# A change to a kernel

A Trainium2 kernel in raw Bass. Each change is traced through the code before it is run; then its result is given, and at the end why.

## The inputs

From the reference program:

~~~python
D_MODEL = 2048
BATCH = 1
SEQ = 512
DEPTH = 1
GRID_W = 64
CTX_LEN = 256
MLA_HEADS = 8
MLA_NOPE = 128
MLA_ROPE = 64
MLA_QK_DIM = MLA_NOPE + MLA_ROPE
MLA_V = 128
MLA_Q_RANK = 512
MLA_KV_RANK = 256
NA_HEADS = 8
NA_HEAD_DIM = 128
NA_KH = 8
NA_KW = 16
MLA_OUT = MLA_HEADS * MLA_V
NA_WIDTH = NA_HEADS * NA_HEAD_DIM
MIX_WIDTH = MLA_OUT + NA_WIDTH
IN_MLA = MLA_Q_RANK + MLA_KV_RANK + MLA_ROPE
IN_WIDTH = IN_MLA + 3 * NA_WIDTH
N_EXPERTS = 16
EC_CAPACITY_FACTOR = 2
D_EXPERT = 1024
ROPE_THETA = 10000.0
EPS = 1e-6
Q_BLOCK = 128
N_MOD = 6
MLA_SCALE = MLA_QK_DIM ** -0.5
NA_SCALE = NA_HEAD_DIM ** -0.5
kernel_name = "hybrid_mla_natten_ec_moe_dit"
_drawn_inputs = setup_inputs
def setup_inputs(seed: int = 0) -> dict:
    key = jax.random.key(seed)
    ks = jax.random.split(key, 32)
    f32 = jnp.float32
    D = D_MODEL
    def nrm(k, shape, scale):
        return jax.random.normal(k, shape, f32) * scale
    def gain(k, shape):
        return 1.0 + 0.02 * jax.random.normal(k, shape, f32)
    return {
        "x": nrm(ks[0], (BATCH, SEQ, D), 1.0),
        "c": nrm(ks[1], (BATCH, D), 1.0),
        "ctx": nrm(ks[2], (BATCH, CTX_LEN, D), 1.0),
        "c_ctx": nrm(ks[3], (D,), 1.0),
        "w_mod": nrm(ks[4], (DEPTH, D, N_MOD * D), 0.5 * D ** -0.5),
        "b_mod": nrm(ks[5], (DEPTH, N_MOD * D), 0.01),
        "g_norm1": gain(ks[6], (DEPTH, D)),
        "w_in": nrm(ks[7], (DEPTH, D, IN_WIDTH), D ** -0.5),
        "g_qa": gain(ks[8], (DEPTH, MLA_Q_RANK)),
        "w_qb": nrm(ks[9], (DEPTH, MLA_Q_RANK, MLA_HEADS * MLA_QK_DIM), MLA_Q_RANK ** -0.5),
        "g_kva": gain(ks[10], (DEPTH, MLA_KV_RANK)),
        "w_kvb": nrm(ks[11], (DEPTH, MLA_KV_RANK, MLA_HEADS * (MLA_NOPE + MLA_V)), MLA_KV_RANK ** -0.5),
        "g_q_mla": gain(ks[12], (DEPTH, MLA_QK_DIM)),
        "g_k_mla": gain(ks[13], (DEPTH, MLA_QK_DIM)),
        "g_q_na": gain(ks[14], (DEPTH, NA_HEAD_DIM)),
        "g_k_na": gain(ks[15], (DEPTH, NA_HEAD_DIM)),
        "rpb_na": nrm(ks[16], (DEPTH, NA_HEADS, 2 * NA_KH - 1, 2 * NA_KW - 1), 0.1),
        "g_out_mla": gain(ks[17], (DEPTH, MLA_OUT)),
        "g_out_na": gain(ks[18], (DEPTH, NA_WIDTH)),
        "w_out": nrm(ks[19], (DEPTH, MIX_WIDTH, D), MIX_WIDTH ** -0.5),
        "g_norm2": gain(ks[20], (DEPTH, D)),
        "w_router": nrm(ks[21], (DEPTH, D, N_EXPERTS), D ** -0.5),
        "w_gate": nrm(ks[22], (DEPTH, N_EXPERTS, D, D_EXPERT), D ** -0.5),
        "w_up": nrm(ks[23], (DEPTH, N_EXPERTS, D, D_EXPERT), D ** -0.5),
        "w_down": nrm(ks[24], (DEPTH, N_EXPERTS, D_EXPERT, D), D_EXPERT ** -0.5),
    }
def setup_inputs(seed=0):
    import zlib
    import numpy as np
    out = dict(_drawn_inputs(seed))
    spreads = {}
    factors = {'b_mod': 3.359,
     'g_norm1': 8.0,
     'g_qa': 8.0,
     'g_kva': 8.0,
     'g_q_mla': 8.0,
     'g_k_mla': 8.0,
     'g_q_na': 8.0,
     'g_k_na': 8.0,
     'rpb_na': 8.0,
     'g_out_mla': 8.0,
     'g_out_na': 8.0,
     'g_norm2': 8.0}
    for name, (base, spread) in spreads.items():
        noise = np.random.default_rng([zlib.crc32(name.encode()), seed]).standard_normal(out[name].shape)
        drawn = base * np.exp(spread * noise) if base else spread * noise
        out[name] = __import__('jax').numpy.asarray(drawn.astype(out[name].dtype))
    for name, factor in factors.items():
        out[name] = (out[name] * factor).astype(out[name].dtype)
    return out
~~~

## The kernel

This version passes the check below. Parts that the changes do not touch are left out, as marked.

~~~python
from contextlib import ExitStack
import numpy as np
import concourse.bass as bass
from concourse import mybir
F32 = mybir.dt.float32
F32R = mybir.dt.float32r
U32 = mybir.dt.uint32
ALU = mybir.AluOpType
ACT = mybir.ActivationFunctionType
AX = mybir.AxisListType
P = 128
D = 2048
KD = D // P
SEQ = 512
CTX = 256
TOK = SEQ + CTX
LT = SEQ // P
AT = TOK // P
GRID_W = 64
ROWS = SEQ // GRID_W
HEADS = 8
NOPE = 128
ROPE = 64
# ... lines 24 to 27 left out
NA_D = 128
# ... lines 29 to 32 left out
N_EXP = 16
F_EXP = 1024
CAP = 2 * SEQ // N_EXP
# ... lines 36 to 38 left out
NB = 512
MODB = D // NB
# ... lines 41 to 47 stand in the diff
SLOT_AT = [4, 5, 0, 2, 6, 7, 1, 3]
HALF = D // 2
# ... lines 50 to 59 left out
W_KV = 4
W_NA = 8
# ... lines 62 to 103 left out
def mod_schedule():
    total = sum(slot_time(s) for s in range(MOD_FIRST, MOD_LAST))
    done, at, plan = 0, 0.0, {}
    for s in range(MOD_FIRST, MOD_LAST):
# ... lines 108 to 110 left out
        done = upto
# ... lines 112 to 170 left out
def out_plan():
    plan, rows = [], 0
    for n in range(8 * LT):
        plan.append(("project", n // LT, n % LT))
        for lag, kind in ((1, "x1_turn"), (2, "route")):
            if n >= lag and (n - lag) // LT % 2 and n - lag < 8 * LT - LT:
                plan.append((kind, (n - lag) // LT // 2, (n - lag) % LT))
        if n >= 7 * LT:
            before = n % LT - 1
            plan += [("x1_turn", MODB - 1, before)] * (before >= 0) + [("project_on", n // LT, n % LT)]
            plan += [("route", MODB - 1, before), ("soft", 0, before)] * (before >= 0) + [("project_end", n // LT, n % LT)]
    nb = MODB - 1
# ... lines 183 to 187 left out
    def take(self, at, *dims):
        at = int(at)
        n = int(np.prod(dims))
        flat = self.tensor[:, at:at + n]
        if len(dims) == 1:
            return flat
        names = "abc"[:len(dims)]
        sizes = dict(zip(names[1:], dims[1:]))
        return flat.rearrange(f"p ({' '.join(names)}) -> p {' '.join(names)}", **sizes)
def build_layer(nc, t, out):
    ctx = ExitStack()
    with ctx:
        def sb(name, shape, dt=F32):
            return ctx.enter_context(nc.sbuf_tensor(name, shape, dt))
        def ps(name, shape):
            return ctx.enter_context(nc.psum_tensor(name, shape, F32))
        def sem(name):
            return ctx.enter_context(nc.semaphore(name))
# ... lines 206 to 211 left out
        K = 256
        arena = Arena(sb("arena", [P, 194 * K]))
        arena_at = nc.sbuf_base - 4 * 194 * K
        def own(name, at, *dims, dt=F32R):
            return nc.alloc_sbuf_tensor_at(name, [P, *dims], dt, offset=arena_at + 4 * int(at))[:]
# ... lines 217 to 267 left out
        gate1_b = arena.take(128 * K, D)
        gated = [arena.take((136 + 2 * i) * K, NB) for i in range(2)]
# ... lines 270 to 283 stand in the diff
        cst = sb("cst", [P, CONSTS])
        def const(name, *dims):
            at, n = CONST_AT[name]
            flat = cst[:, at:at + n]
            return flat if len(dims) < 2 else flat.rearrange("p (a b) -> p a b", b=dims[1])
        ident, sel = const("ident"), const("sel")
        cos2, sin2 = const("cos2", LT, ROPE), const("sin2", LT, ROPE)
# ... lines 291 to 301 stand in the diff
        mul2 = sb("mul2", [P, KD])
        shift2 = modcol2[:, 0:KD]
        halves = sb("halves", [P, 8])
# ... lines 305 to 308 left out
        st = sb("st", [P, 128])
        rope_t = sb("rope_t", [P, 2, ROPE])
        kpe_eps = sb("kpe_eps", [P, AT])
# ... lines 312 to 323 stand in the diff
        b_ss, b_ms, b_rstd = st[:, 18:22], st[:, 22:24], st[:, 24:26]
        n_ss, n_ms, n_rs = (st[:, a:a + 8] for a in (26, 34, 42))
        q_ss, q_ms, q_rs = (st[:, a:a + 8] for a in (50, 58, 66))
        k_ss, k_ms, k_rs = (st[:, a:a + 2] for a in (74, 76, 78))
        mx, mx2, nmx = st[:, 80:82], st[:, 82:84], st[:, 84:86]
        lsum, rinv = st[:, 86:90], st[:, 90:94]
# ... lines 330 to 336 stand in the diff
        TM = ps("TM", [P, 1024])
        TN = ps("TN", [P, 512])
        MJ = ps("MJ", [P, 512])
        TR = ps("TR", [P, 512])
# ... lines 341 to 343 left out
        MODBANK, RSTD_BANK = (POOL6[4], POOL6[5]), POOL6[3]
        AFF = [POOL6[2], POOL6[3]]
        M_JUNK = MJ[:, 256:256 + QK]
# ... lines 347 to 353 stand in the diff
        ma_in = [sem(f"ma_in{i}") for i in range(MOD_RING)]
        ma_used, ma_sum, ma_col, ma_free = (sem(n) for n in ("ma_used", "ma_sum", "ma_col", "ma_free"))
# ... lines 356 to 380 left out
        xr_in, gate1_in, router_in = sem("xr_in"), sem("gate1_in"), sem("router_in")
        y_full, y_free, x1_add = sem("y_full"), sem("y_free"), sem("x1_add")
# ... lines 383 to 402 stand in the diff
            elif w == 3:
                eng.wait_ge(acc_full, LT)
# ... lines 405 to 409 left out
        def mod_piece(block, kq):
            return t["w_mod"][block, kq].rearrange("p (k n) -> p k n", n=NB)
# ... lines 412 to 417 stand in the diff
        @block.sync
        def _(sp):
            def load_w(w):
                if w >= 3:
                    wait_used(sp, w - 3)
                if w < W_KV:
                    src = t["w_qa"][w]
                elif w < W_NA:
                    src = t["w_kv"][w - W_KV]
                else:
                    src = t["w_na"][(w - W_NA) // 4, (w - W_NA) % 4]
                n = src.shape[1]
                sp.dma_start(w_raw[w % 3][:, 0:n], src).then_inc(wr_in[w % 3], 16)
# ... lines 431 to 442 left out
            def load_mod(m):
# ... lines 444 to 446 left out
                if mod_is_row(mb) and kq == 0:
                    if mb == 0:
                        sp.wait_ge(zeroed, 2)
                    else:
                        before = mb - 1 if mod_is_row(mb - 1) else MODB - 1
# ... lines 452 to 458 left out
            def load_na(g):
                s, a = na_in[g % 2], g % 2
                cols = slice(g * NA_D, (g + 1) * NA_D)
# ... lines 462 to 506 left out
            sp.wait_ge(modrow_out, 16 * 2 * MODB)
            sp.dma_start(gate1_b[:], modrow_d[0:1, :].partition_broadcast(P)).then_inc(gate1_in, 16)
            sp.wait_ge(m_rope, LT * HEADS)
            sp.dma_start(w_router, t["w_router"].rearrange("p (k e) -> p k e", e=N_EXP)).then_inc(router_in, 16)
            sp.dma_start(tri, t["tri"]).then_inc(router_in, 16)
# ... lines 512 to 542 stand in the diff
                n = 4 * pos + kq
                if kq == 0 and pos >= 2:
# ... lines 545 to 559 left out
            def three_passes(dst, k, tile, w, j, n, first, last):
                rows = slice(tile * P, (tile + 1) * P)
                cols = slice(j * n, (j + 1) * n)
# ... lines 563 to 565 left out
            def qa_step(k):
# ... lines 567 to 574 left out
                    if k == KD - 1:
                        mm.then_inc(acc_full, 1)
# ... lines 577 to 583 stand in the diff
            pe.matmul(TR[:, 0:CTX], ones[:], sqsum[:, SEQ:TOK], start=True, stop=True).then_inc(ss_step, 1)
# ... lines 585 to 592 left out
            for tile in range(AT):
                pe.wait_ge(diag_set, tile + 1)
                dst = RSTD_BANK[:, tile * P:(tile + 1) * P] if tile < LT else TR[:, (tile - LT) * P:(tile - LT + 1) * P]
                pe.matmul(dst, ones[:], diag[tile % 2], start=True, stop=True).then_inc(rb_full, 1)
# ... lines 597 to 617 left out
            def turn(n):
# ... lines 619 to 621 left out
                if n < LT:
                    src = [norm_q[n % 2][:, i * P:(i + 1) * P] for i in range(4)]
                elif n < Q_ACC:
                    src = [norm_kv[n % 2][:, i * P:(i + 1) * P] for i in range(2)]
                else:
                    src = [na_nrm[n % 2][:, i, :] for i in range(4)]
# ... lines 628 to 671 left out
            for s in range(S_FROM, S_TO):
                if 0 <= s < len(SLOTS):
# ... lines 674 to 677 left out
                    if w % 4 == 0 and n >= 6:
                        before = n - 6
# ... lines 680 to 766 left out
            def project(p, tile, steps):
# ... lines 768 to 773 left out
                cols = slice(tile * P, (tile + 1) * P)
# ... lines 775 to 794 left out
            def route(nb, tile):
# ... lines 796 to 849 left out
            def gather(pair, q):
# ... lines 851 to 859 stand in the diff
                for i in range(4):
                    k = 4 * q + i
                    for tile in range(LT):
                        mm = pe.matmul(dst[:, i * P:(i + 1) * P], x1[:, tile, k * P:(k + 1) * P], member[:, tile, :],
                                       start=(tile == 0), stop=(tile == LT - 1))
                mm.then_inc(xt2_full, 1)
# ... lines 866 to 881 stand in the diff
                    for e in range(2):
                        mm = pe.matmul(GU[b][64 * e:64 * e + CAP, :], xsT[:, k, 64 * e:64 * e + CAP],
                                       w[:, 2 * (b // 2) + e, (b % 2) * NB:(b % 2 + 1) * NB],
                                       start=(k == 0), stop=(k == KD - 1))
                mm.then_inc(moe_used, 1)
            def turn_act(pair):
                pe.wait_ge(act_done, 2 * (pair + 1))
# ... lines 889 to 894 stand in the diff
                                          act[:, f * P:(f + 1) * P], ident[:])
                    mm.then_inc(at2_full, 1)
            def down(pair, i):
# ... lines 898 to 905 stand in the diff
                        for e in range(2):
                            mm = pe.matmul(GU[2 * (i // 4) + b][64 * e:64 * e + CAP, :], actT[:, f, 64 * e:64 * e + CAP],
                                           w[:, 2 * j + e, b * NB:(b + 1) * NB], start=(f == 0), stop=(f == KF - 1))
                mm.then_inc(moe_used, 1)
            for pair in range(PAIRS):
                more = pair + 1 < PAIRS
                for k in range(KD):
                    if pair == 0 and k in (0, 2, 6, 10):
# ... lines 914 to 919 stand in the diff
                    gather(pair + 1, 0)
                turn_act(pair)
                if more:
                    gather(pair + 1, 1)
                for i in range(KF):
# ... lines 925 to 932 stand in the diff
            sc.dma_start(cst[:], t["consts"]).then_inc(const_in, 16)
            sc.wait_ge(c_in, 16)
            sc.activation(cexp[:], ccol[:], ACT.Exp, scale=-1.0).then_inc(c_exp, 1)
# ... lines 936 to 983 left out
            def turned(n):
# ... lines 985 to 994 left out
                else:
# ... lines 996 to 1001 left out
                    gain, dst = (gqn, qT_d) if b < 2 else (gkn, kT_d)
# ... lines 1003 to 1064 left out
            def take_out(h, u):
                n, tile, group = UNITS * h + u, u // 2, u % 2
                one = rinv[:, n % 4:n % 4 + 1]
# ... lines 1068 to 1102 left out
            def take_x1(nb, tile):
# ... lines 1104 to 1107 left out
                sc.copy(x1T[r % 2], TR[:].rearrange("p (a b) -> p a b", b=P)).then_inc(xt_free, 1)
                if r:
                    sc.wait_ge(e_sqd, r)
                sc.activation(junk_d, x1[:, tile, nb * NB:(nb + 1) * NB], ACT.Square,
# ... lines 1112 to 1118 stand in the diff
                if kind == "project" and tile == 0 and 1 <= a < 2 * MODB - 1:
                    for c in range(SPLITS):
                        high_w_out(a + 1, c)
                elif kind == "x1_turn":
# ... lines 1123 to 1143 stand in the diff
            po.memset(halves[:], -0.5).then_inc(half_set, 1)
            po.memset(csil[:], 0.0).then_inc(zeroed, 1)
            po.memset(brow[:], 0.0).then_inc(zeroed, 1)
            po.wait_ge(half_set, 2)
            def root(ms, out_ap, done, n=1):
                po.tensor_tensor(out_ap, ms, halves[:, 0:n], ALU.pow).then_inc(done, 1)
            po.wait_ge(ss_step, 4)
            root(x_ms, x_rstd, ss_step, AT)
            def rotate(dst, rows, tile, scratch, done, n0):
                half = ROPE // 2
                po.tensor_tensor(scratch[:, 0, :], rows, cos2[:, tile, :], ALU.mult).then_inc(done, 1)
                po.tensor_tensor(scratch[:, 1, 0:half], rows[:, half:ROPE], sin2[:, tile, 0:half], ALU.mult).then_inc(done, 1)
                po.tensor_tensor(scratch[:, 1, half:ROPE], rows[:, 0:half], sin2[:, tile, half:ROPE], ALU.mult).then_inc(done, 1)
                po.wait_ge(done, n0 + 3)
                return po.tensor_tensor(dst, scratch[:, 0, :], scratch[:, 1, :], ALU.add)
            def roots(n):
# ... lines 1160 to 1162 left out
                one = slice(n % 2, n % 2 + 1)
# ... lines 1164 to 1183 left out
            def root_prep(g, i):
                m = PREP * g + i
                po.wait_ge(mj_squared, m + 1)
                if i < LT:
                    one = slice(4 * (g % 2) + i, 4 * (g % 2) + i + 1)
# ... lines 1189 to 1199 left out
                else:
                    one = slice(i % 2, i % 2 + 1)
                    if g or i >= LT + 2:
                        po.wait_ge(m_nrmd, AT * g + max(i - LT - 1, 0))
                    po.tensor_scalar(k_ms[:, one], k_ss[:, one], 1.0 / QK, kpe_eps[:, i - LT:i - LT + 1], ALU.mult, ALU.add).then_inc(m_msd, 1)
                    po.wait_ge(m_msd, m + 1)
                    root(k_ms[:, one], k_rs[:, one], m_rsd)
            def pads(a):
                po.memset(na_kT[a][:, 0:HALO], 0.0).then_inc(pads_set, 1)
                po.memset(na_kT[a][:, HALO + SEQ:NA_KEYS], 0.0).then_inc(pads_set, 1)
# ... lines 1210 to 1212 left out
                po.memset(na_v[a][HALO:P, SEQ // P, :], 0.0).then_inc(pads_set, 1)
                po.wait_ge(pads_set, PADS * a + 4)
                po.memset(m_q2T[a][ROPE:P, :], 0.0).then_inc(pads_set, 1)
# ... lines 1216 to 1222 stand in the diff
                    roots(n)
                n = acc_at(s, ROTATE_LAG)
# ... lines 1225 to 1239 left out
            po.tensor_scalar(g_ms, g_ss, 1.0 / (HEADS * VD), EPS, ALU.mult, ALU.add).then_inc(g_msd, 1)
            po.wait_ge(g_msd, 1)
            root(g_ms, g_rs, g_rsd, 2 * LT)
            for tile in range(LT):
                one = slice(tile, tile + 1)
                po.wait_ge(e_sumd, tile + 1)
# ... lines 1246 to 1280 stand in the diff
                    ve.wait_ge(x_add, k - 1)
                ve.tensor_tensor(sqsum, sqsum, sq[k % 2], ALU.add).then_inc(x_add, 1)
# ... lines 1283 to 1287 left out
            def mod_columns(pos):
                b = MOD_ORDER[pos]
                ve.wait_ge(ma_col, pos + 1)
                ve.tensor_tensor(modcol[:, 4 * b:4 * b + 4, :], MJ[:, 0:8].rearrange("p (a b) -> p a b", b=2),
                                 bcol[:, 4 * b:4 * b + 4].unsqueeze(2).broadcast_to([P, 4, 2]), ALU.add).then_inc(ma_free, 1)
            ve.wait_ge(ss_step, 1)
            ve.tensor_copy(rowsum[0:1, 0:SEQ], RSTD_BANK[0:1, :])
            ve.tensor_copy(rowsum[0:1, SEQ:TOK], TR[0:1, 0:CTX]).then_inc(ss_step, 1)
# ... lines 1296 to 1338 left out
            def normed(n):
                one = slice(n % 2, n % 2 + 1)
# ... lines 1341 to 1358 left out
            def mod_op(j):
                mb, k = j // KD, j % KD
                acc, c = modacc[mb % 2], csil[:, k, 0:1]
# ... lines 1362 to 1453 left out
            def take_turned(h, u):
                n = UNITS * h + u
                ve.wait_ge(exp_done, n + 1)
                one = slice(n % 4, n % 4 + 1)
# ... lines 1458 to 1467 left out
            def low_out(h, u):
                n, tile = UNITS * h + u, u // 2
                k, cols = (u % 2) * HEADS + h, slice(tile * P, (tile + 1) * P)
# ... lines 1471 to 1503 left out
            def residual(p, tile):
                n, group, nb = LT * p + tile, p % 2, p // 2
                cols = slice(nb * NB, (nb + 1) * NB)
# ... lines 1507 to 1512 left out
                if n >= LT:
                    ve.wait_ge(x1_add, n - LT + 1)
                ve.tensor_tensor(x1[:, tile, cols], x1[:, tile, cols], gated[n % 2], ALU.add).then_inc(x1_add, 1)
            def take_logits(nb, tile):
                r = LT * nb + tile
                ve.wait_ge(lg_part, r + 1)
                if nb == 0:
                    ve.tensor_copy(logits[:, tile, :], MJ[:, 0:N_EXP]).then_inc(lg_take, 1)
                else:
                    ve.wait_ge(lg_take, r - LT + 1)
                    ve.tensor_tensor(logits[:, tile, :], logits[:, tile, :], MJ[:, 0:N_EXP], ALU.add).then_inc(lg_take, 1)
            def soft(tile):
# ... lines 1525 to 1538 stand in the diff
                ve.tensor_scalar(p, p, r_inv[:, one], None, ALU.mult).then_inc(lg_aff, 1)
            def take_aff(tile):
                n = P // ROWS
                ve.wait_ge(at_full, tile + 1)
                dst = affT[0:N_EXP, :].rearrange("e (r c) -> e c r", c=GRID_W)[:, n * tile:n * tile + n, :]
                ve.tensor_copy(dst, AFF[tile % 2][0:N_EXP, 0:P].rearrange("e (c r) -> e c r", r=ROWS)).then_inc(at_free, 1)
            def square_sum(tile):
                ve.wait_ge(e_sqd, LT * (MODB - 1) + tile + 1)
                ve.tensor_reduce(e_sum[:, tile:tile + 1], e_ss[:, tile, :], AX.X, ALU.add).then_inc(e_sumd, 1)
            for kind, a, tile in OUT_PLAN:
                if kind == ("project" if a < 2 * MODB - 1 else "project_end"):
                    residual(a, tile)
                    if (a, tile) == (1, 0):
                        ve.wait_ge(lb_full, 1)
                        ve.tensor_copy(lbrow[:], MJ[0:1, 128:128 + N_EXP]).then_inc(lb_set, 1)
# ... lines 1554 to 1572 left out
            for r in range(CAP // 8):
                eight = slice(8 * r, 8 * r + 8)
                if r:
                    ve.wait_ge(top_step, 2 * r)
                ve.max(topv[:, eight], scores_e).then_inc(top_step, 1)
                ve.wait_ge(top_step, 2 * r + 1)
                ve.match_replace(scores_e, topv[:, eight], scores_e, -1.0).then_inc(top_step, 1)
            ve.wait_ge(top_step, 2 * CAP // 8)
# ... lines 1581 to 1583 left out
            ve.tensor_copy(picked_t[:], SN[:, 0:LT * N_EXP].rearrange("p (a b) -> p a b", b=N_EXP)).then_inc(pk_set, 1)
            ve.wait_ge(slot_full, 1)
            ve.wait_ge(pk_set, 1)
            ve.tensor_tensor(slot_t[:], TN[:, 0:LT * N_EXP].rearrange("p (a b) -> p a b", b=N_EXP), picked_t[:],
                             ALU.mult).then_inc(slot_set, 1)
            ve.wait_ge(slot_set, 1)
# ... lines 1590 to 1595 stand in the diff
                                 ALU.is_equal).then_inc(member_set, 1)
            def take_xsT(pair, q):
                ve.wait_ge(xt2_full, 4 * pair + q + 1)
                src = (TR, MJ)[q % 2]
                for i in range(4):
                    k = 4 * q + i
# ... lines 1602 to 1633 stand in the diff
                    ve.wait_ge(silu_done, 2 * pair + b + 1)
                    cols = slice(b * NB, (b + 1) * NB)
                    ve.tensor_tensor(act[:, cols], TM[:, cols], act[:, cols], ALU.mult).then_inc(act_done, 1)
                for q in range(2):
                    ve.wait_ge(at2_full, 2 * pair + q + 1)
                    ve.tensor_copy(actT[:, 4 * q:4 * q + 4, :], (SN, TN)[q][:].rearrange("p (a b) -> p a b", b=P)).then_inc(at2_free, 1)
                if more:
                    for q in range(3):
# ... lines 1642 to 1659 stand in the diff
    CONST_AT[_name] = (sum(n for _, n in CONST_SIZES[:len(CONST_AT)]), _n)
COLUMN_ORDER = np.arange(SEQ).reshape(ROWS, GRID_W).T.reshape(-1)
def shape_constants():
# ... lines 1663 to 1668 left out
    def by_tile(a):
        return np.ascontiguousarray(a.reshape(LT, P, ROPE).transpose(1, 0, 2)).reshape(P, LT * ROPE)
    return {
        "ident": np.eye(P, dtype=np.float32),
# ... lines 1673 to 1679 stand in the diff
    return np.asarray(v).reshape(-1, P).T
# ... lines 1681 to 1696 left out
def laid_out(inputs):
# ... lines 1698 to 1702 left out
    consts = shape_constants() | {
        "g1": columns(g["g_norm1"]), "g2": columns(g["g_norm2"]), "gqa": columns(g["g_qa"]), "gkva": columns(g["g_kva"]),
        "gq_b": np.tile(g["g_q_mla"], (P, 1)), "gkt_b": np.tile(g["g_k_mla"][NOPE:], (P, 1)),
# ... lines 1706 to 1741 left out
~~~

## The check

Each version is built for the chip and then run in the instruction-level simulator with its race detector on. The run must end, and the outputs must be finite and agree with the reference within bounds. A version can fail by a data race, a semaphore race, a deadlock, NaN or inf, wrong values, a read of memory that it has not written, or a refusal by the build. The simulator fills memory that was never written with NaN and refuses most reads of bytes that still belong to an earlier tile. The race detector takes semaphore waits and drains, with what follows from them, as order. Queue order serves between TensorE's matmuls and transposes, except in the row-tile case below; on another engine it does not order a compute instruction's write after an earlier compute instruction's read, whatever the distance. It also counts as data races, when nothing orders them, two engines on one PSUM bank and 32-partition quadrant, reads included; two matmuls from different row tiles of one tiling mode into one bank and quadrant; and two Pool instructions in which different Q7 cores both read or both write the same 16 partitions, the cores being counted from each operand's start partition. A wait on an engine's compute instruction covers its earlier compute instructions. Most reads of SBUF or PSUM bytes last written under another tensor's name are refused, padding included.

## Change 1, to the kernel above

~~~diff
--- before.py
+++ after.py
@@ -41,7 +41,8 @@
 NEG = -3.0e38
 KF = F_EXP // P
 PAIRS = N_EXP // 2
-RING = 8
+PRE = 8
+RING = 6
 PIECES = KD + KF
 KV_N = IN_MLA - Q_RANK
 QKV_N = Q_RANK // P * QK + KV_RANK // P * (NOPE + VD)
@@ -270,14 +271,16 @@
         x1T = [arena.take((140 + 2 * i) * K, 4, P) for i in range(2)]
         junk_d = arena.take(144 * K, NB)
         x1 = arena.take(160 * K, LT, D)
-        moe_w = [arena.take(16 * s * K, 4, F_EXP) for s in range(RING)]
-        moe_wd = [arena.take(16 * s * K, 4, HALF) for s in range(RING)]
-        moe_row = [arena.take(16 * s * K, 2 * D) for s in range(RING)]
+        moe_w = [arena.take(16 * s * K, 4, F_EXP) for s in SLOT_AT]
+        moe_wd = [arena.take(16 * s * K, 4, HALF) for s in SLOT_AT]
+        moe_row = [arena.take(16 * s * K, 2 * D) for s in SLOT_AT]
+        acc = [arena.take((16 * SLOT_AT[RING + i // 2] + 8 * (i % 2)) * K, D) for i in range(LT)]
         gate2_b = arena.take(128 * K, D)
         act = arena.take(136 * K, F_EXP)
         actT = arena.take(140 * K, KF, P)
         xsT = arena.take(144 * K, KD, P)
-        y_sb = arena.take(152 * K, D)
+        y_sb = arena.take(152 * K, HALF)
+        y_lo, y_hi = own("y_lo", 152 * K, HALF), own("y_hi", 156 * K, HALF)
         member = arena.take(192 * K, LT, P)
         picked = arena.take(156 * K, SEQ)[0:N_EXP]
         tri = arena.take(159 * K, P)
@@ -291,11 +294,12 @@
         g1, g2, gqa, gkva, gq_b, gkt_b = (const(n) for n in ("g1", "g2", "gqa", "gkva", "gq_b", "gkt_b"))
         gk_nope, gqn, gkn, gout = (const(n) for n in ("gk_nope", "gqn", "gkn", "gout"))
         bcol, bcol2 = const("bcol"), const("bcol2")
-        slot_no, token_no = const("slot_no"), const("token_no")
+        slot_no = const("slot_no")
         ones = sb("ones", [P, P])
         ccol = sb("ccol", [P, 2, KD])
         cexp = sb("cexp", [P, 2, KD])
         csil = sb("csil", [P, KD, 32])
+        memberT = nc.alloc_sbuf_tensor_at("memberT", [P, SEQ], F32R, offset=nc.sbuf_base - 4 * KD * 32)[:]
         modcol = sb("modcol", [P, 2 * KD, 2])
         mul1 = sb("mul1", [P, KD, 2])
         modcol2 = sb("modcol2", [P, 2 * KD])
@@ -312,12 +316,11 @@
         lbrow = sb("lbrow", [1, N_EXP])
         lbias = sb("lbias", [P, N_EXP])
         logits = sb("logits", [P, LT, N_EXP])
-        probs_r = sb("probs_r", [P, LT, N_EXP + 1])
+        probs_r = sb("probs_r", [P, LT, N_EXP])
         picked_t = logits
         slot_t = rope_t[:, 0, :].rearrange("p (a b) -> p a b", b=N_EXP)
         affT = brow
         topv = arena.take(158 * K, CAP)[0:N_EXP]
-        idx_even, idx_odd = (st[0:CAP, a:a + 3].bitcast(U32) for a in (20, 23))
         g_now = st[:, 26:28]
         x_ms, x_rstd = st[:, 0:AT], st[:, 6:6 + AT]
         qa_ss, qa_ms, qa_rstd = (st[:, a:a + 2] for a in (12, 14, 16))
@@ -330,7 +333,7 @@
         g_ss, g_ms, g_rs = (st[:, a:a + 8] for a in (94, 102, 110))
         o_ss = sb("o_ss", [P, UNITS, HEADS])
         e_ss = sb("e_ss", [P, LT, MODB])
-        e_sum, e_ms, e_rs = (st[:, a:a + 4] for a in (0, 4, 8))
+        e_sum, e_ms, e_rs, e_inv = (st[:, a:a + 4] for a in (0, 4, 8, 20))
         r_mx, r_nmx, r_sum, r_inv = (st[:, a:a + 2] for a in (12, 14, 16, 18))
         SM = ps("SM", [P, 1024])
         SN = ps("SN", [P, 512])
@@ -347,7 +350,7 @@
         O = (TM[:, 768:768 + VD], TN[:, 0:VD])
         OT = (TM[:, 896:896 + P], TN[:, P:2 * P])
         c_in, const_in, zeroed, half_set = (sem(n) for n in ("c_in", "const_in", "zeroed", "half_set"))
-        c_exp, c_rec, c_sil = sem("c_exp"), sem("c_rec"), sem("c_sil")
+        c_exp, c_step = sem("c_exp"), sem("c_step")
         tok_in = [sem(f"tok_in{i}") for i in range(4)]
         x_sq, x_add, ss_step, diag_set, rb_full, rb_copied = (
             sem(n) for n in ("x_sq", "x_add", "ss_step", "diag_set", "rb_full", "rb_copied"))
@@ -383,20 +386,21 @@
         mul2_set, route_set, lb_full, lb_set = sem("mul2_set"), sem("route_set"), sem("lb_full"), sem("lb_set")
         xt_full, xt_free, lg_part, lg_take = sem("xt_full"), sem("xt_free"), sem("lg_part"), sem("lg_take")
         e_sqd, e_sumd, e_msd, e_rsd = (sem(n) for n in ("e_sqd", "e_sumd", "e_msd", "e_rsd"))
-        lg_set, lg_mx, lg_nm, lg_exp, lg_rec, lg_aff, at_full, at_free = (
-            sem(n) for n in ("lg_set", "lg_mx", "lg_nm", "lg_exp", "lg_rec", "lg_aff", "at_full", "at_free"))
-        x1_out = sem("x1_out")
-        x1_last = sem("x1_last")
-        top_step, tokens_set, x1_scaled = sem("top_step"), sem("tokens_set"), sem("x1_scaled")
+        lg_step, lg_exp, lg_rec, lg_aff, at_full, at_free = (
+            sem(n) for n in ("lg_step", "lg_exp", "lg_rec", "lg_aff", "at_full", "at_free"))
+        out_done = sem("out_done")
+        top_step, x1_scaled = sem("top_step"), sem("x1_scaled")
         picked_set, pk_full, pk_set, slot_full, slot_set = (
             sem(n) for n in ("picked_set", "pk_full", "pk_set", "slot_full", "slot_set"))
         member_set, ix_full = sem("member_set"), sem("ix_full")
-        moe_in = [sem(f"moe_in{i}") for i in range(RING)]
+        moe_in = [sem(f"moe_in{i}") for i in range(PRE)]
         moe_used = sem("moe_used")
         gate2_in, pay_set = sem("gate2_in"), sem("pay_set")
         xt2_full, xt2_free = sem("xt2_full"), sem("xt2_free")
-        silu_done, act_done, at2_full, at2_free, y_done, sc_out = (
-            sem(n) for n in ("silu_done", "act_done", "at2_full", "at2_free", "y_done", "sc_out"))
+        silu_done, act_done, at2_full, at2_free, y_done = (
+            sem(n) for n in ("silu_done", "act_done", "at2_full", "at2_free", "y_done"))
+        y_high, y_low, mt_full, mt_set, add_full, acc_done = (
+            sem(n) for n in ("y_high", "y_low", "mt_full", "mt_set", "add_full", "acc_done"))
         def wait_used(eng, w):
             if w >= W_KV and w % 4 == 3:
                 eng.wait_ge(acc_full, first_acc(w) + tiles_of(w))
@@ -412,6 +416,10 @@
         def by_tokens(d, tile, cols):
             n = P // ROWS
             return d.rearrange("(r c) n -> c r n", c=GRID_W)[n * tile:n * tile + n, :, cols]
+        def moe_slot(n):
+            return n if n < PRE else (n - PRE) % RING
+        def moe_count(n):
+            return 16 if n < PRE else 16 * ((n - PRE) // RING + 2)
         def moe_piece(pair, i):
             return t["w_gate_up"][pair, i] if i < KD else t["w_down"][pair, i - KD]
         block = ctx.enter_context(nc.Block())
@@ -512,31 +520,28 @@
             sp.wait_ge(ot_full, UNITS * HEADS)
             sp.wait_ge(o_free, UNITS * HEADS)
             sp.dma_start(x1[:], t["tokens"].rearrange("(t p) n -> p t n", p=P)).then_inc(xr_in, 16)
-            def store_x1(tile, cols):
-                sp.dma_start(by_tokens(out[0], tile, cols), x1[:, tile, cols]).then_inc(x1_out, 16)
-            def moe_load(pair, i, n_slot):
-                sp.dma_start(moe_row[SLOT_AT[n_slot]], moe_piece(pair, i)).then_inc(moe_in[n_slot], 16)
+            def moe_load(n):
+                sp.dma_start(moe_row[moe_slot(n)], moe_piece(n // PIECES, n % PIECES)).then_inc(moe_in[moe_slot(n)], 16)
             for p in range(2, 2 * MODB):
                 sp.wait_ge(y_full, LT * (p - 1))
                 load_w_out(p)
-                if p >= 3 and p % 2:
-                    nb = p // 2 - 1
-                    sp.wait_ge(x1_add, LT * (2 * nb + 2))
-                    for tile in range(LT):
-                        store_x1(tile, slice(nb * NB, (nb + 1) * NB))
             sp.wait_ge(y_full, LT * (2 * MODB - 1))
             for n in range(4):
-                moe_load(0, n, n)
+                moe_load(n)
             sp.wait_ge(y_free, LT * 2 * MODB)
-            for n in range(4, 8):
-                moe_load(0, n, n)
+            for n in range(4, PRE):
+                moe_load(n)
             sp.dma_start(gate2_b[:], modrow_d[1:2, :].partition_broadcast(P)).then_inc(gate2_in, 16)
-            for n in range(RING, PAIRS * PIECES):
-                sp.wait_ge(moe_used, n - RING + 1)
-                moe_load(n // PIECES, n % PIECES, n % RING)
-            sp.wait_ge(sc_out, 32 * PAIRS + 32)
-            sp.wait_ge(x1_out, 16 * X1_STORES)
-            sp.wait_ge(x1_last, 16)
+            for n in range(PRE, PAIRS * PIECES):
+                before = n - PRE if n < PRE + RING else n - RING
+                sp.wait_ge(moe_used, before + 1)
+                moe_load(n)
+            for half in range(2):
+                cols = slice(half * HALF, (half + 1) * HALF)
+                for tile in range(LT):
+                    sp.wait_ge(acc_done, 16 * (PAIRS - 1) + 8 * half + 2 * tile + 2)
+                    sp.dma_start(by_tokens(out[0], tile, cols), acc[tile][:, cols]).then_inc(out_done, 16)
+            sp.wait_ge(out_done, 16 * 2 * LT)
         @block.tensor
         def _(pe):
             def mod_quarter(pos, kq):
@@ -577,7 +582,7 @@
                 if j == 3 and kq < 3:
                     mm.then_inc(w_used, 1)
             pe.wait_ge(half_set, 2)
-            pe.wait_ge(c_sil, 1)
+            pe.wait_ge(c_step, 3)
             pe.wait_ge(const_in, 16)
             pe.wait_ge(x_add, KD - 1)
             pe.matmul(RSTD_BANK, ones[:], sqsum[:, 0:SEQ], start=True, stop=True)
@@ -851,9 +856,11 @@
                 if q == 0:
                     pe.wait_ge(member_set, pair + 1)
                     if pair:
-                        pe.wait_ge(pay_set, 4 * pair)
+                        pe.wait_ge(pay_set, 2 * pair)
                     else:
                         pe.wait_ge(x1_scaled, LT)
+                if q == 1 and pair:
+                    pe.wait_ge(mt_set, pair)
                 if 4 * pair + q >= 2:
                     pe.wait_ge(xt2_free, 16 * pair + 4 * (q - 1))
                 dst = (TR, MJ)[q % 2]
@@ -866,16 +873,30 @@
             def rows_of(pair):
                 pe.wait_ge(xt2_free, KD * (pair + 1))
                 for tile in range(LT):
-                    pe.matmul(TR[:, 0:N_EXP + 1], member[:, tile, :], probs_r[:, tile, :], start=(tile == 0), stop=(tile == LT - 1))
+                    mm = pe.matmul(TR[:, 0:N_EXP], member[:, tile, :], probs_r[:, tile, :], start=(tile == 0), stop=(tile == LT - 1))
+                mm.then_inc(ix_full, 1)
+            def turn_member(pair):
+                pe.wait_ge(xt2_free, KD * (pair + 1))
                 for tile in range(LT):
-                    mm = pe.matmul(TR[0:CAP, 32:33 + N_EXP], member[:, tile, 64:64 + CAP], probs_r[:, tile, :],
-                                   start=(tile == 0), stop=(tile == LT - 1))
-                mm.then_inc(ix_full, 1)
+                    mm = pe.transpose(MJ[:, tile * P:(tile + 1) * P], member[:, tile, :], ident[:])
+                mm.then_inc(mt_full, 1)
+            def spread(pair, half, lo, hi):
+                if lo == 0 and half == 0:
+                    pe.wait_ge(mt_set, pair + 1)
+                for o in range(lo, hi):
+                    tile, b = o // 2, o % 2
+                    m = 16 * pair + 8 * half + o
+                    pe.wait_ge(y_low, 4 * pair + 2 * half + b + 1)
+                    if m >= 2:
+                        pe.wait_ge(acc_done, m - 1)
+                    rows, cols = memberT[:, tile * P:(tile + 1) * P], slice(b * NB, (b + 1) * NB)
+                    pe.matmul((SN, TN)[b][:], rows, y_hi[:, cols], start=True, stop=False)
+                    pe.matmul((SN, TN)[b][:], rows, y_lo[:, cols], start=False, stop=True).then_inc(add_full, 1)
             GU = [SM[:, 0:512], SM[:, 512:1024], TM[:, 0:512], TM[:, 512:1024]]
             def gate_up(pair, k):
                 n = PIECES * pair + k
-                pe.wait_ge(moe_in[n % RING], 16 * (n // RING + 1))
-                w = moe_w[SLOT_AT[n % RING]]
+                pe.wait_ge(moe_in[moe_slot(n)], moe_count(n))
+                w = moe_w[moe_slot(n)]
                 for b in range(4):
                     if pair and k == 0 and b % 2 == 0:
                         pe.wait_ge(y_done, 4 * pair - 2 + b)
@@ -889,6 +910,7 @@
                 for q in range(2):
                     if pair:
                         pe.wait_ge(at2_free, 2 * pair)
+                        pe.wait_ge(acc_done, 16 * pair)
                     for i in range(4):
                         f = 4 * q + i
                         mm = pe.transpose(SN[:, i * P:(i + 1) * P] if q == 0 else TN[:, i * P:(i + 1) * P],
@@ -898,8 +920,8 @@
                 n = PIECES * pair + KD + i
                 if i == 0:
                     pe.wait_ge(at2_free, 2 * pair + 2)
-                pe.wait_ge(moe_in[n % RING], 16 * (n // RING + 1))
-                w = moe_wd[SLOT_AT[n % RING]]
+                pe.wait_ge(moe_in[moe_slot(n)], moe_count(n))
+                w = moe_wd[moe_slot(n)]
                 for j in range(2):
                     f = 2 * (i % 4) + j
                     for b in range(2):
@@ -914,6 +936,10 @@
                         gather(0, (k + 2) // 4)
                     pe.wait_ge(xt2_free, KD * pair + k + 1)
                     gate_up(pair, k)
+                    if pair and 1 <= k <= 4:
+                        spread(pair - 1, 1, 2 * k - 2, 2 * k)
+                    if k == 12:
+                        turn_member(pair)
                 if pair == 0:
                     rows_of(0)
                 if more:
@@ -925,8 +951,11 @@
                     down(pair, i)
                     if more and i in (1, 3):
                         gather(pair + 1, 2 + i // 2)
-                    if more and i == 5:
+                    if more and i == 4:
                         rows_of(pair + 1)
+                    if i in (4, 5, 6):
+                        spread(pair, 0, (0, 2, 5)[i - 4], (2, 5, 8)[i - 4])
+            spread(PAIRS - 1, 1, 0, 8)
         @block.scalar
         def _(sc):
             sc.dma_start(ccol[:], t["c_col"].rearrange("p (a b) -> p a b", b=KD)).then_inc(c_in, 16)
@@ -1112,7 +1141,7 @@
                               accum_out=e_ss[:, tile, nb:nb + 1]).then_inc(e_sqd, 1)
             def router_exp(tile):
                 one = slice(tile % 2, tile % 2 + 1)
-                sc.wait_ge(lg_nm, tile + 1)
+                sc.wait_ge(lg_step, 3 * tile + 3)
                 sc.activation(probs_r[:, tile, 0:N_EXP], logits[:, tile, :], ACT.Exp, bias=r_nmx[:, one],
                               accum_out=r_sum[:, one]).then_inc(lg_exp, 1)
             for kind, a, tile in OUT_PLAN:
@@ -1123,21 +1152,26 @@
                     take_x1(a, tile)
                 elif kind == "soft":
                     router_exp(tile)
-                if (kind, a) == ("route", MODB - 1):
-                    sc.wait_ge(x1_add, LT * (2 * MODB - 1) + tile + 1)
-                    sc.dma_start(by_tokens(out[0], tile, slice(D - NB, D)), x1[:, tile, D - NB:D]).then_inc(x1_last if tile == LT - 1 else x1_out, 16)
-            sc.wait_ge(x1_out, 16 * X1_STORES)
             for tile in range(LT):
-                sc.wait_ge(e_rsd, tile + 1)
-                if tile == LT - 1:
-                    sc.wait_ge(x1_last, 16)
+                sc.wait_ge(e_rsd, 2 * tile + 1)
                 sc.activation(x1[:, tile, :], x1[:, tile, :], ACT.Copy, scale=e_rs[:, tile:tile + 1]).then_inc(x1_scaled, 1)
+            def high_rows(pair, half):
+                for b in range(2):
+                    cols = slice(b * NB, (b + 1) * NB)
+                    sc.wait_ge(y_done, 4 * pair + 2 * half + b + 1)
+                    sc.copy(y_hi[:, cols], y_sb[:, cols]).then_inc(y_high, 1)
             for pair in range(PAIRS):
+                if pair:
+                    high_rows(pair - 1, 1)
+                sc.wait_ge(mt_full, pair + 1)
+                sc.copy(memberT, MJ[:]).then_inc(mt_set, 1)
                 sc.wait_ge(moe_used, PIECES * pair + KD)
                 if pair:
                     sc.wait_ge(at2_full, 2 * pair)
                 for b in range(2):
                     sc.activation(act[:, b * NB:(b + 1) * NB], SM[:, b * NB:(b + 1) * NB], ACT.Silu).then_inc(silu_done, 1)
+                high_rows(pair, 0)
+            high_rows(PAIRS - 1, 1)
         @block.gpsimd
         def _(po):
             po.memset(ones[:], 1.0).then_inc(half_set, 1)
@@ -1216,7 +1250,6 @@
                 po.memset(m_k2T[a][ROPE:P, :], 0.0).then_inc(pads_set, 1)
                 po.wait_ge(pads_set, PADS * a + 6)
             po.wait_ge(const_in, 16)
-            po.tensor_copy(probs_r[:, :, N_EXP], token_no).then_inc(tokens_set, 1)
             for s in range(S_FROM, S_TO):
                 n = acc_at(s, 1)
                 if n is not None and n < V_ACC:
@@ -1246,35 +1279,17 @@
                 po.tensor_scalar(e_ms[:, one], e_sum[:, one], 1.0 / D, EPS, ALU.mult, ALU.add).then_inc(e_msd, 1)
                 po.wait_ge(e_msd, tile + 1)
                 root(e_ms[:, one], e_rs[:, one], e_rsd)
-            def scatter(dst, odd, a, cols, done):
-                idx = (idx_even, idx_odd)[odd]
-                po.indirect_dma_start(dst, bass.IndirectOffsetOnAxis(ap=idx[:, a:a + 1], axis=0),
-                                      y_sb[64 * odd:64 * odd + CAP, cols], None, compute_op=ALU.add).then_inc(sc_out, 16)
-                po.wait_ge(sc_out, 16 * done)
-            po.wait_ge(x1_out, 16 * X1_STORES)
-            po.wait_ge(x1_last, 16)
-            for pair in range(PAIRS):
-                if pair + 1 < PAIRS:
-                    po.wait_ge(pay_set, 4 * (pair + 1))
-                    po.wait_ge(y_done, 4 * (pair + 1))
-                    scatter(out[0], 0, pair % 2, slice(0, D), 2 * pair + 1)
-                    scatter(out[0], 1, pair % 2, slice(0, D), 2 * pair + 2)
-                else:
-                    po.wait_ge(pay_set, 4 * pair + 6)
-                    for half in range(2):
-                        po.wait_ge(y_done, 4 * pair + 2 * half + 2)
-                        for odd in range(2):
-                            scatter(out[0].rearrange("a (b n) -> (a b) n", n=HALF), odd, 1 + half,
-                                    slice(half * HALF, (half + 1) * HALF), 2 * pair + 2 * half + odd + 1)
+                po.wait_ge(e_rsd, 2 * tile + 1)
+                po.tensor_tensor(e_inv[:, one], e_ms[:, one], e_rs[:, one], ALU.mult).then_inc(e_rsd, 1)
         @block.vector
         def _(ve):
             ve.wait_ge(c_exp, 1)
-            ve.tensor_scalar(cexp[:], cexp[:], 1.0, None, ALU.add).then_inc(c_rec, 1)
-            ve.wait_ge(c_rec, 1)
-            ve.reciprocal(cexp[:], cexp[:]).then_inc(c_rec, 1)
-            ve.wait_ge(c_rec, 2)
+            ve.tensor_scalar(cexp[:], cexp[:], 1.0, None, ALU.add).then_inc(c_step, 1)
+            ve.wait_ge(c_step, 1)
+            ve.reciprocal(cexp[:], cexp[:]).then_inc(c_step, 1)
+            ve.wait_ge(c_step, 2)
             ve.wait_ge(zeroed, 2)
-            ve.tensor_tensor(csil[:, :, 0:2].rearrange("p k c -> p c k"), ccol[:], cexp[:], ALU.mult).then_inc(c_sil, 1)
+            ve.tensor_tensor(csil[:, :, 0:2].rearrange("p k c -> p c k"), ccol[:], cexp[:], ALU.mult).then_inc(c_step, 1)
             for k in range(1, KD):
                 ve.wait_ge(x_sq, k + 1)
                 if k >= 2:
@@ -1525,14 +1540,14 @@
                 a = tile % 2
                 one = slice(a, a + 1)
                 p = probs_r[:, tile, 0:N_EXP]
-                ve.wait_ge(e_rsd, tile + 1)
+                ve.wait_ge(e_rsd, 2 * tile + 1)
                 ve.wait_ge(lg_take, LT * (MODB - 1) + tile + 1)
                 ve.scalar_tensor_tensor(logits[:, tile, :], logits[:, tile, :], e_rs[:, tile:tile + 1], lbias[:],
-                                        ALU.mult, ALU.add).then_inc(lg_set, 1)
-                ve.wait_ge(lg_set, tile + 1)
-                ve.tensor_reduce(r_mx[:, one], logits[:, tile, :], AX.X, ALU.max).then_inc(lg_mx, 1)
-                ve.wait_ge(lg_mx, tile + 1)
-                ve.tensor_scalar(r_nmx[:, one], r_mx[:, one], -1.0, None, ALU.mult).then_inc(lg_nm, 1)
+                                        ALU.mult, ALU.add).then_inc(lg_step, 1)
+                ve.wait_ge(lg_step, 3 * tile + 1)
+                ve.tensor_reduce(r_mx[:, one], logits[:, tile, :], AX.X, ALU.max).then_inc(lg_step, 1)
+                ve.wait_ge(lg_step, 3 * tile + 2)
+                ve.tensor_scalar(r_nmx[:, one], r_mx[:, one], -1.0, None, ALU.mult).then_inc(lg_step, 1)
                 ve.wait_ge(lg_exp, tile + 1)
                 ve.reciprocal(r_inv[:, one], r_sum[:, one]).then_inc(lg_rec, 1)
                 ve.wait_ge(lg_rec, tile + 1)
@@ -1590,6 +1605,7 @@
             def members(pair):
                 if pair:
                     ve.wait_ge(ix_full, pair)
+                    ve.wait_ge(mt_full, pair)
                 ve.tensor_tensor(member.rearrange("p t (e s) -> p t e s", s=CAP),
                                  slot_no.unsqueeze(1).unsqueeze(1).broadcast_to([P, LT, 2, CAP]),
                                  slot_t[:, :, 2 * pair:2 * pair + 2].unsqueeze(3).broadcast_to([P, LT, 2, CAP]),
@@ -1602,32 +1618,43 @@
                     ve.tensor_scalar(xsT[:, k, :], src[:, i * P:(i + 1) * P], mul2[:, k:k + 1], shift2[:, k:k + 1],
                                      ALU.mult, ALU.add).then_inc(xt2_free, 1)
             def take_rows(pair):
-                a = slice(pair % 2, pair % 2 + 1)
                 ve.wait_ge(ix_full, pair + 1)
-                if pair >= 2:
-                    ve.wait_ge(sc_out, 32 * (pair - 1))
-                for e, idx in enumerate((idx_even, idx_odd)):
+                for e in range(2):
                     rows = slice(64 * e, 64 * e + CAP)
-                    token = TR[0:CAP, 32 * e + N_EXP:32 * e + N_EXP + 1]
-                    ve.tensor_copy(g_now[rows, a], TR[rows, 2 * pair + e:2 * pair + e + 1]).then_inc(pay_set, 1)
-                    if pair + 1 < PAIRS:
-                        ve.tensor_copy(idx[:, a], token).then_inc(pay_set, 1)
-                    else:
-                        for half in range(2):
-                            ve.tensor_scalar(idx[:, 1 + half:2 + half], token, 2.0, float(half), ALU.mult, ALU.add).then_inc(pay_set, 1)
+                    ve.tensor_copy(g_now[rows, pair % 2:pair % 2 + 1], TR[rows, 2 * pair + e:2 * pair + e + 1]).then_inc(pay_set, 1)
             def scaled_rows(pair, half):
                 ve.wait_ge(moe_used, PIECES * pair + KD + 4 * half + 4)
                 for b in (2 * half, 2 * half + 1):
                     src = (SM, TM)[half][:, (b % 2) * NB:(b % 2 + 1) * NB]
                     cols = slice(b * NB, (b + 1) * NB)
-                    ve.scalar_tensor_tensor(y_sb[:, cols], src, g_now[:, pair % 2:pair % 2 + 1], gate2_b[:, cols],
+                    ve.scalar_tensor_tensor(y_sb[:, (b % 2) * NB:(b % 2 + 1) * NB], src, g_now[:, pair % 2:pair % 2 + 1], gate2_b[:, cols],
                                             ALU.mult, ALU.mult).then_inc(y_done, 1)
+                for b in range(2):
+                    cols = slice(b * NB, (b + 1) * NB)
+                    ve.wait_ge(y_high, 4 * pair + 2 * half + b + 1)
+                    ve.tensor_tensor(y_lo[:, cols], y_sb[:, cols], y_hi[:, cols].bitcast(F32), ALU.subtract).then_inc(y_low, 1)
+            def accumulate(pair, half):
+                for o in range(8):
+                    m, tile, b = 16 * pair + 8 * half + o, o // 2, o % 2
+                    cols = slice((2 * half + b) * NB, (2 * half + b + 1) * NB)
+                    src, dst = (SN, TN)[b][:], acc[tile][:, cols]
+                    ve.wait_ge(add_full, m + 1)
+                    if pair == 0:
+                        if m == 0:
+                            ve.wait_ge(x1_scaled, LT)
+                            ve.wait_ge(e_rsd, 2 * LT)
+                        ve.scalar_tensor_tensor(dst, x1[:, tile, cols], e_inv[:, tile:tile + 1], src, ALU.mult, ALU.add).then_inc(acc_done, 1)
+                    else:
+                        ve.wait_ge(acc_done, m - 15)
+                        ve.tensor_tensor(dst, dst, src, ALU.add).then_inc(acc_done, 1)
             members(0)
             for q in range(4):
                 take_xsT(0, q)
             take_rows(0)
             for pair in range(PAIRS):
                 more = pair + 1 < PAIRS
+                if pair:
+                    accumulate(pair - 1, 1)
                 if more:
                     members(pair + 1)
                 for b in range(2):
@@ -1642,18 +1669,17 @@
                         take_xsT(pair + 1, q)
                 if pair == 0:
                     ve.wait_ge(gate2_in, 16)
-                else:
-                    ve.wait_ge(sc_out, 32 * pair)
-                ve.wait_ge(pay_set, 4 * pair + (4 if more else 6))
+                ve.wait_ge(pay_set, 2 * pair + 2)
                 scaled_rows(pair, 0)
                 if more:
                     take_xsT(pair + 1, 3)
                     take_rows(pair + 1)
+                accumulate(pair, 0)
                 scaled_rows(pair, 1)
-X1_STORES = LT * MODB - 1
+            accumulate(PAIRS - 1, 1)
 CONST_SIZES = (("ident", P), ("cos2", LT * ROPE), ("sin2", LT * ROPE), ("sel", 2), ("g1", KD), ("g2", KD), ("gqa", Q_RANK // P),
                ("gkva", KV_RANK // P), ("gq_b", QK), ("gkt_b", ROPE), ("gk_nope", 1), ("gqn", 1), ("gkn", 1), ("gout", KD),
-               ("bcol", 2 * KD), ("bcol2", 2 * KD), ("slot_no", CAP), ("token_no", LT))
+               ("bcol", 2 * KD), ("bcol2", 2 * KD), ("slot_no", CAP))
 CONSTS = sum(n for _, n in CONST_SIZES)
 CONST_AT = {}
 for _name, _n in CONST_SIZES:
@@ -1673,7 +1699,6 @@
         "cos2": by_tile(np.concatenate([cos, cos], axis=-1)),
         "sin2": by_tile(np.concatenate([-sin, sin], axis=-1)),
         "slot_no": np.tile(np.arange(1, CAP + 1, dtype=np.float32), (P, 1)),
-        "token_no": np.ascontiguousarray(COLUMN_ORDER.reshape(LT, P).T).astype(np.float32),
         "sel": (np.arange(P)[:, None] % 32 == np.arange(2)[None]).astype(np.float32),
     }
 def columns(v):
~~~

### Trace

1. The diff in order.
 - Constants: `PRE = 8`, `RING = 6`.
 - Arena: `moe_w`, `moe_wd`, `moe_row` are indexed through `SLOT_AT`. New `acc[0..3]`, half-width `y_sb`, F32R names `y_lo` (152K) and `y_hi` (156K).
 - `memberT` is laid over `csil`; `e_inv` is st 20:24; `probs_r` is 16 wide; token constants go.
 - Semaphores: `c_step` and `lg_step` merge others; `y_high`, `y_low`, `mt_full`, `mt_set`, `add_full`, `acc_done`, `out_done` are new.
 - SP: x1 stores go, new ring, final stores from `acc`.
 - PE: `turn_member` (MJ), `spread` (SN/TN), shorter `rows_of`.
 - Scalar: `high_rows`, the `memberT` copy. Pool: `e_inv`, no scatter. Vector: `y_lo`, `accumulate`.

2. Does the ring keep data until it is used? Loads n=0..7 take slots 0..7. n=8 takes slot 0 and waits `moe_used` 1, after piece 0; its count is 32. n=13 takes slot 5 and waits 6. n=14 takes slot 0 again, with `before` = 8, so it waits 9, and its count is 48. The last, n=191, has 183%6=3; its previous occupant is 185, and it waits 186. Slots 6 and 7 serve only pieces 6 and 7, count 16. The counts agree.

3. Does `acc` overlap a live slot? `SLOT_AT[6]`=1 and `SLOT_AT[7]`=3, so `acc` covers 16K-32K and 48K-64K, each tile 8K = 2048 floats. Slots 0..5 sit at 4,5,0,2,6,7. The first `acc` write follows `add_full` 1, which PE raises after pieces 6 and 7 were consumed. No overlap.

4. Is `memberT` exactly over `csil`? `csil` holds 16*32*4 = 2048 bytes per partition, just allocated; `memberT` is 512*4 = 2048 bytes at base minus 2048. Its first write is `sc.copy(memberT, MJ[:])` after `mt_full`. Modulation, the user of `csil`, finished before gate1 was broadcast, far upstream. The first read under the new name waits `mt_set`.

5. `c_step` goes 1, 2, 3 with waits 1, 2, and PE at 3. `lg_step` gives 3t+1, 3t+2, 3t+3; `router_exp` waits 3t+3. All increments are Vector's, each behind a wait on the previous one or on `lg_exp`. `e_rsd`: root gives 2t+1, Pool waits for that, `e_inv` gives 2t+2; users wait 2t+1, or 8 for all of `e_inv`. One engine posts them, and the middle one is waited. `e_inv` = ms*ms^-0.5 = 1/rstd, so x1*e_rs*e_inv restores x1. `e_inv` shares bytes only with early `b_ss`/`b_ms`; `r_inv` ends at 20.

6. Can in-place scaling of x1 race now that the store waits are gone? The stores themselves are gone. `e_rsd` 2t+1 follows `square_sum`, which follows the last Square of that tile. Scalar copied TR from that tile's PE turn before the Square, so PE's reads are over too.

7. Member path. `turn_member(pair)` at k=12 waits `xt2_free` 16(pair+1), which frees MJ from `take_xsT` q=3. In pair 0 the last gather is issued at k=10, before this. Scalar copies MJ and raises `mt_set`. The next write to MJ is `gather(pair+1, 1)`, which waits `mt_set` pair+1. Member is overwritten by `members(pair+1)` only after `ix_full` pair+1 and `mt_full` pair+1. Does the `memberT` copy for pair overtake `spread(pair-1,1)`? That runs at k=1..4, before the k=12 transposes; PE completes matmuls in order, and `mt_full` covers them.

8. Shapes: `memberT[:, tile]` is [128 slots, 128 tokens], y_hi cols [128 slots, 512], output [128 tokens, 512], one bank. Slots 64e+s use all 128 rows with CAP=64. Both operands are F32R, written through F32R names by Scalar and Vector. hi + lo carries y. `start=True` then False is a clean group, and down's groups lie in SM/TM, other banks.

9. y buffers, pair 0 half 0: Vector writes `y_sb` with `y_done` 1, 2; Scalar copies to `y_hi`, `y_high` 1, 2. Vector waits `y_high` b+1 before overwriting the same bytes as `y_lo`, so Scalar's read is over. Is reading `y_sb` a wrong-name read the next time? `scaled_rows` rewrites all of it under the arena name first. May half 1 overwrite `y_lo` while PE reads? `accumulate(pair,0)` precedes it and waits all eight `add_full`. Scalar's `y_hi` write follows `y_done`, which follows those waits. Next pair's half 0 follows `accumulate(pair,1)`. `picked`, `topv`, `tri` at 156K-160K were read before `slot_set`.

10. SN/TN. In `spread`, m waits `acc_done` m-1, i.e. accumulation m-2, the same bank. m=0,1: the last reader was the actT copy, and down i=0 waited `at2_free` 2. For pair 3, m=48 waits 47, given by accumulate(2,1). `turn_act(3)` waits `acc_done` 48. PE writes one bank while Vector reads the other. `accumulate` has one PSUM input, which VectorE permits; for pair>0 it waits m-15, the previous write of that dst.

11. Deadlock walk, middle pair p. PE k=0 needs `y_done` 4p, raised at the start of scaled_rows(p-1,1). Scalar's `high_rows(p-1,1)` comes before its `mt_full` wait, so `y_low` arrives and spreads at k=1..4 go while Vector accumulates. Vector then blocks in `members(p+1)` until k=12; PE needs nothing from it before then. After down 3, Vector does scaled_rows(p,0), Scalar having finished Silu, then take_xsT q=3. PE's rows_of(p+1) at i=4 waits for exactly that, then raises `ix_full`; take_rows goes on, and spreads at i=4,5,6 feed accumulate(p,0). Only then does scaled_rows(p,1) wait for down 7, which does not need it. Pair 0: `take_rows(0)` stands before the loop and waits for rows_of(0) after k=15; nothing earlier needs Vector more. The last pair: PE's tail spread is fed by Scalar's tail `high_rows` and Vector's tail `accumulate`.

12. g_now: column p%2 is rewritten by take_rows(p+1), last read by scaled_rows(p-1,1); the `y_high` wait there follows those reads' `y_done`. TR after take_rows is guarded by `pay_set` 2*pair. Final stores wait 112+8*half+2*tile+2, after both b writes of that tile; at most 128, the total. `out_done` reaches 8*16 = 128 as waited. New semaphores (six for y/mt/acc plus three replacements) match those dropped.

13. Weighing: no fault was found. The riskiest new access is the in-place `y_lo` over `y_sb` while Scalar and PE use those rows; `ve.wait_ge(y_high, ...)` and `ve.wait_ge(add_full, m + 1)` close it. Left-out lines could still use a removed name, which the printed lines do not suggest. The forecast is a pass.

Verdict before the run: it passes the check (chance of passing: 84 in 100).

### Result

The version passed the check. It also gave the right result on a Trainium2 chip.

## Why change 1 passed

A near version deadlocked:

~~~text
DeadlockException: Deadlock detected!
simulate(): machine quiescent with 14 timeline(s) still parked — deadlock:
  Core 0: DVE waits for PE, PE waits for DVE.
  Core 0: DVE is stuck at I-15564 (TensorCopy, kernel.py:1624): ix_full (Sem229) is 1 and must be >= 2. PE I-6779 (Matmult, kernel.py:876) would add 1, but comes 11 instructions after I-6765, where PE is stuck; 6 more instructions would add to it.
  Core 0: PE is stuck at I-6765 (Matmult, kernel.py:893): acc_done (Sem253) is 0 and must be >= 1. DVE I-15569 (TensorScalarPtr, kernel.py:1646) would add 1, but comes 3 instructions after I-15564, where DVE is stuck; 127 more instructions would add to it.
  Core 0: ACT is stuck at
~~~

From that version to this one:

~~~diff
--- before.py
+++ after.py
@@ -952,8 +952,8 @@
                     if more and i in (1, 3):
                         gather(pair + 1, 2 + i // 2)
+                    if more and i == 4:
+                        rows_of(pair + 1)
                     if i in (4, 5, 6):
                         spread(pair, 0, (0, 2, 5)[i - 4], (2, 5, 8)[i - 4])
-                    if more and i == 5:
-                        rows_of(pair + 1)
             spread(PAIRS - 1, 1, 0, 8)
         @block.scalar
~~~

The easiest place to break is the order on PE in the down loop. `accumulate(0, 0)` on Vector stands after `take_rows(1)`, which waits `ix_full` 2. Only `rows_of(1)` raises that. `spread` has two banks, SN and TN, so o=0 and 1 go free, but o=2 waits `acc_done` 1, which the first accumulation gives.

In this version `if more and i == 4: rows_of(pair + 1)` comes before the spreads of i=4, so `ix_full` 2 is on its way before PE can wait for `acc_done`. `rows_of(1)` itself waits `xt2_free` 32. `take_xsT(1, 3)` gives that after `gather(1, 3)` at i=3 and `scaled_rows(0, 0)`, neither of which needs a spread.

The near version put `rows_of` after the i=5 spread (o=2 to 4). Its message shows the cycle: DVE stuck at I-15564 with `ix_full` 1 and 2 needed, PE stuck at I-6765 with `acc_done` 0 and 1 needed. PE's increment I-6779 comes 11 instructions after I-6765, and DVE's I-15569 3 after I-15564.

The rule is from the code and message: each engine's stream passes its waits in order, so an increment behind a blocked wait never comes.

The trace in hindsight. Step 11 decided it: it places `rows_of(p+1)` at i=4, then `take_rows`, then the spreads feeding `accumulate(p,0)`. It did not note that this holds only because `rows_of` precedes the i=5 spread, whose o=2 is the first to need an accumulation of this half, and step 13 named the `y_lo` overwrite as the riskiest access instead.

Step 12 is false in "column p%2 is rewritten by take_rows(p+1)": that call writes column (p+1)%2, the one `scaled_rows(p-1,1)` last read, so its closure stands.

Steps 4 and 6 rested partly on left-out lines, the modulation users of `csil` and the turn of x1. The pass settles both for the race detector, and the doubt about removed names.

To carry over. When a change interleaves a two-bank produce and accumulate loop with other work, find the first trip whose wait needs the consumer. Check that everything the consumer waits for from the producer before it, directly or through another engine, is issued earlier on the producer's queue.
